# A change to a kernel

A Trainium2 kernel in raw Bass. Each change is traced through the code before it is run; then its result is given, and at the end why.

## The inputs

From the reference program:

~~~python
D_MODEL = 1024
BATCH = 1
SEQ = 256
DEPTH = 1
SSD_EXPAND = 2
SSD_INNER = SSD_EXPAND * D_MODEL
SSD_HEAD_DIM = 64
SSD_HEADS = SSD_INNER // SSD_HEAD_DIM
SSD_GROUPS = 4
SSD_STATE = 128
SSD_CONV = 4
SSD_CHUNK = 128
XBC_WIDTH = SSD_INNER + 2 * SSD_GROUPS * SSD_STATE
DIFF_HEADS = 8
DIFF_HEAD_DIM = D_MODEL // (2 * DIFF_HEADS)
DIFF_V_DIM = 2 * DIFF_HEAD_DIM
DIFF_WIDTH = DIFF_HEADS * DIFF_V_DIM
Q_BLOCK = 128
REL_BUCKETS = 32
REL_MAX_DIST = 128
MEM_LEN = 256
MEM_HEADS = 4
MEM_HEAD_DIM = D_MODEL // MEM_HEADS
N_EXPERTS = 64
TOP_K = 8
N_EXPERT_GROUPS = 8
TOP_GROUPS = 4
EXPERT_FF = 256
SHARED_FF = 256
ROUTED_SCALE = 2.5
DN_ALPHA = (2.0 * DEPTH) ** 0.25
DN_BETA = (8.0 * DEPTH) ** -0.25
NORM_EPS = 1e-5
IN_WIDTH = SSD_INNER + XBC_WIDTH + SSD_HEADS + 3 * DIFF_WIDTH + 2 * D_MODEL
kernel_name = "hybrid_ssd_diffattn_moe_deepnorm"
~~~

The reference program's inputs, by name, type and shape:

~~~text
x: float32 [1, 256, 1024]
mem: float32 [1, 256, 1024]
w_in: float32 [1, 1024, 10272]
conv_w: float32 [1, 4, 3072]
conv_b: float32 [1, 3072]
dt_bias: float32 [1, 32]
a_log: float32 [1, 32]
d_skip: float32 [1, 32]
ssd_norm_g: float32 [1, 2048]
lambda_q1: float32 [1, 64]
lambda_k1: float32 [1, 64]
lambda_q2: float32 [1, 64]
lambda_k2: float32 [1, 64]
subln_g: float32 [1, 128]
rel_bias: float32 [32, 8]
w_ssd_br: float32 [1, 2048, 1024]
w_diff_br: float32 [1, 1024, 1024]
w_mix_out: float32 [1, 1024, 1024]
ln1_g: float32 [1, 1024]
ln1_b: float32 [1, 1024]
w_cq: float32 [1, 1024, 1024]
w_ckv: float32 [1, 1024, 2048]
w_co: float32 [1, 1024, 1024]
ln2_g: float32 [1, 1024]
ln2_b: float32 [1, 1024]
w_router: float32 [1, 1024, 64]
router_bias: float32 [1, 64]
w_exp_gu: float32 [1, 64, 1024, 512]
w_exp_down: float32 [1, 64, 256, 1024]
w_sh_gu: float32 [1, 1024, 512]
w_sh_down: float32 [1, 256, 1024]
ln3_g: float32 [1, 1024]
ln3_b: float32 [1, 1024]
~~~

## The kernel

This version passes the check below. Parts that the changes do not touch are left out, as marked.

~~~python
import math
from contextlib import ExitStack
import numpy as np
import concourse.bass as bass
from concourse import mybir
F32 = mybir.dt.float32
F32R = mybir.dt.float32r
I32 = mybir.dt.int32
ALU = mybir.AluOpType
ACT = mybir.ActivationFunctionType
AX = mybir.AxisListType
P = 128
SEQ = 256
TB = SEQ // P
D = 1024
KB = D // P
INNER = 2048
SSD_HEADS = 32
HEAD = 64
GROUPS = 4
# ... lines 21 to 23 left out
NXB = XBC // P
XS_BLOCKS = INNER // P
DIFF_HEADS = 8
# ... lines 27 to 41 left out
EPS = 1e-5
LAM_INIT = 0.8 - 0.6 * math.exp(0.0)
SUBLN_SCALE = 1.0 - LAM_INIT
MASKED = -1.0e30
TILE = 4096
# ... lines 47 to 70 left out
C_ID, C_TRI, C_STRICT, C_ONES, C_IOTA = 0, 128, 256, 384, 512
# ... lines 72 to 75 left out
C_SSDG = C_CONVB + NXB
C_DSKIP = C_SSDG + XS_BLOCKS
C_SUBLN = C_DSKIP + XS_BLOCKS
# ... lines 79 to 85 left out
def out_index(kind, k=0):
    return OUT0[kind] + k
# ... lines 88 to 92 left out
def layer_kernel(nc, small, rows, lnp, xT_in, memT_in, x_in, wdense, wstream, wshd, out):
    ctx = ExitStack()
    with ctx:
        def sb(name, shape, offset, dt=F32):
            return nc.alloc_sbuf_tensor_at(name, shape, dt, offset=offset)
        def sem(name):
            return ctx.enter_context(nc.semaphore(name))
        KIB = 1024
# ... lines 101 to 115 left out
        exp_alog = tiny("exp_alog", [P, SSD_HEADS])
# ... lines 117 to 155 left out
        G = A + 8 * KIB
        FR = G + 8 * KIB
        E = FR + 8 * KIB
        C = E + 16 * KIB
        Z = C + 16 * KIB
        H = Z + 16 * KIB
        L = H + 16 * KIB
        SL3 = RING0 + 3 * 16 * KIB
        SL4 = SL3 + 16 * KIB
# ... lines 165 to 168 left out
        MEM = RING0 + 40 * KIB
# ... lines 170 to 176 left out
        rel = sb("rel", [P, DIFF_HEADS, SEQ], G)
        rel_flipped = sb("rel_flipped", [P, DIFF_HEADS, SEQ], H)
        ln1 = sb("ln1", [P, 2, D], Z + 8 * KIB)
        ln2 = sb("ln2", [P, 2, D], G)
        v = sb("v", [P, TB, D], FR)
        qT = sb("qT", [P, DIFF_HEADS, SEQ], E)
        kT = sb("kT", [P, DIFF_HEADS, SEQ], E + 8 * KIB)
        oT = qT
        oT_r = (sb("oT_hi", [P, DIFF_HEADS, SEQ], C, F32R), sb("oT_lo", [P, DIFF_HEADS, SEQ], E, F32R))
        xsdt = sb("xsdt", [P, TB, INNER], C)
        sqd = sb("sqd", [P, DIFF_HEADS, SEQ], C)
        xres = sb("xres", [P, TB, D], C + 8 * KIB)
        z = sb("z", [P, XS_BLOCKS, SEQ], Z)
        gt = sb("gt", [P, 2 * KB, SEQ], H)
        xc = sb("xc", [P, NXB, SEQ], SL4)
        yT_r = (sb("yT_hi", [P, XS_BLOCKS, SEQ], Z, F32R), sb("yT_lo", [P, XS_BLOCKS, SEQ], SL4, F32R))
        cbm = sb("cbm", [P, GROUPS, 3 * P], SL4 + XS_BLOCKS * KIB)
        memT = sb("memT", [P, KB, SEQ], MEM)
        memT_r = (sb("memT_hi", [P, KB, SEQ], G, F32R), sb("memT_lo", [P, KB, SEQ], MEM, F32R))
# ... lines 196 to 198 left out
        dec = sb("dec", [P, TB, 4, P], SL3)
        a_tri = [sb(f"a_tri_{n}", [P, TB, 4, P], SL3 + (4 + 7 * i) * KIB, F32R) for i, n in enumerate(("hi", "lo"))]
        bds = sb("bds", [P, 384], SL3)
        PADDED = SEQ + CONV - 1
        xpad = sb("xpad", [P, 4, PADDED], SL3 + 8 * KIB)
        acc = sb("acc", [P, 2, SEQ], SL3 + 8 * KIB + 4160)
# ... lines 205 to 211 stand in the diff
        qcT = sb("qcT", [P, KB, SEQ], Z + 8 * KIB)
        pc = sb("pc", [P, MEM_HEADS, TB, SEQ], H)
        pcT = sb("pcT", [P, MEM_HEADS, TB, SEQ], H + 8 * KIB)
        ocT_r = (sb("ocT_hi", [P, KB, SEQ], A, F32R), sb("ocT_lo", [P, KB, SEQ], Z, F32R))
# ... lines 216 to 253 left out
        W = [ctx.enter_context(nc.psum_tensor(f"work{i}", [P, 512], F32)) for i in range(4)]
        ident = cs[:, C_ID:C_ID + P]
# ... lines 256 to 258 left out
        ones = cs[:, C_ONES:C_ONES + P]
# ... lines 260 to 265 left out
        ssd_g = cs[:, C_SSDG:C_SSDG + XS_BLOCKS]
        d_skip = cs[:, C_DSKIP:C_DSKIP + XS_BLOCKS]
        subln = cs[:, C_SUBLN:C_SUBLN + 1]
# ... lines 269 to 271 left out
        rel_scratch = nc.dram_tensor("rel_scratch", [DIFF_HEADS, 384], F32, kind="Internal").ap()
# ... lines 273 to 293 left out
        seg_mm = sem("seg_mm")
        logit_mm = sem("logit_mm")
        y_mm = sem("y_mm")
        off_mm = sem("off_mm")
# ... lines 298 to 303 stand in the diff
        cav_mm = sem("cav_mm")
        score_mm = sem("score_mm")
        scoreT_mm = sem("scoreT_mm")
        hsT_mm = sem("hsT_mm")
# ... lines 308 to 328 left out
        attnT_cp = sem("attnT_cp")
        av_cp = sem("av_cp")
        z_silu = sem("z_silu")
        squared = sem("squared")
        gate_sig = sem("gate_sig")
        rms_sqrt = sem("rms_sqrt")
# ... lines 335 to 368 left out
        xs_cp = sem("xs_cp")
        amax_done = sem("amax_done")
        masked_dec = sem("masked_dec")
        attn_done = sem("attn_done")
# ... lines 373 to 379 stand in the diff
        ln_var = sem("ln_var")
        ln_done = sem("ln_done")
        cmax_done = sem("cmax_done")
        cprob_done = sem("cprob_done")
# ... lines 384 to 403 left out
        def two_blocks(bank):
            return bank[:].rearrange("p (b s) -> p b s", b=2)
# ... lines 406 to 410 left out
        def _(sp):
# ... lines 412 to 420 left out
            def expert_half(place, x, half):
                cols = slice(half * (TILE // 2), (half + 1) * (TILE // 2))
                sp.dma_start(places[place][half], wstream[x][:, cols]).then_inc(expert_ld[place][half], 16)
# ... lines 424 to 437 left out
            for m in range(RAW_TILES, CHUNK0["cvb"] // 2):
                dense_tile(m)
                if m == 7:
                    sp.wait_ge(rel_cp, 1)
                    sp.dma_start(rel_scratch, bds[0:DIFF_HEADS, :]).then_inc(rel_ld, 16)
                if m == 8:
                    sp.wait_ge(rel_ld, 16)
                    sp.dma_start(rel_flipped[:],
                                 bass.AP(rel_scratch.tensor, 0, [[1, P], [384, DIFF_HEADS], [1, SEQ]])
# ... lines 447 to 449 left out
            for m in range(CHUNK0["cvb"] // 2, CHUNK0["co"] // 2 + RAW_TILES):
# ... lines 451 to 457 left out
            sp.wait_ge(proj_ready, out_index("cvb", 3) + 1)
# ... lines 459 to 497 left out
        def _(pool):
            def decays(i):
                for t in range(TB):
# ... lines 501 to 504 left out
                    for dst, a in zip(a_tri, a_r):
                        nc.gpsimd.tensor_tensor(dst[:, t], tri.unsqueeze(1).to_broadcast([P, 4, P]),
                                                a[:, t, 4 * i:4 * i + 4].bitcast(F32).unsqueeze(2
                                                    ).to_broadcast([P, 4, P]), ALU.mult).then_inc(gdec_done, 1)
# ... lines 509 to 521 left out
            pool.wait_ge(y_mm, XS_BLOCKS // 2)
            pool.wait_ge(off_mm, XS_BLOCKS // 2)
            pool.wait_ge(xend_done, XS_BLOCKS // 2)
            pool.dma_start(xres[:], x_in).then_inc(xres_ld, 16)
            pool.wait_ge(proj_ready, out_index("ssd", KB - 1) + 1)
            pool.dma_start(ln1[:], lnp[0:1].rearrange("a b d -> (a b) d").partition_broadcast(P)).then_inc(ln_ld, 16)
            pool.wait_ge(proj_ready, out_index("cvb", 3) + 1)
# ... lines 529 to 534 left out
            nc.gpsimd.tensor_tensor(xres[:, 1, :], xres[:, 1, :], ln2[:, 1, :], ALU.add).then_inc(norm_pool, 1)
# ... lines 536 to 544 left out
        def _(act):
# ... lines 546 to 560 left out
            def leave_tokens(kind, k, dst, col0=0, then_round=True):
                c = col0 + k // TB * SEQ
                leave(kind, k, dst[:, k % TB, c:c + SEQ], then_round=then_round)
# ... lines 564 to 574 left out
            for b in range(NXB):
# ... lines 576 to 580 left out
                if b == 8:
# ... lines 582 to 584 left out
                    nc.scalar.activation(exp_alog[:], row[:, R_ALOG:R_ALOG + SSD_HEADS], ACT.Exp
# ... lines 586 to 588 left out
            for h in range(DIFF_HEADS):
# ... lines 590 to 603 left out
            for k in range(8):
                leave_tokens("v", k, v)
            for i in range(8):
# ... lines 607 to 618 left out
                for j in range(2):
                    leave(kind, k0 + j, dst[:, k0 + j, :])
                    if i == 7:
                        act.wait_ge(memT_ld, 16)
                        nc.scalar.activation(memT_r[0][:, 4 * j:4 * j + 4, :], memT[:, 4 * j:4 * j + 4, :], ACT.Copy
                                             ).then_inc(mem_rounded, 1)
                act.wait_ge(off_mm, i + 1)
                if i >= 1:
                    act.wait_ge(y_done, i)
# ... lines 628 to 632 left out
                nc.scalar.activation(attnT[:], W[0][:, 0:384], ACT.Copy).then_inc(attnT_cp, 1)
# ... lines 634 to 636 left out
                nc.scalar.activation(oT[:, i, :], W[1][:, 0:SEQ], ACT.Copy).then_inc(av_cp, 1)
                round_chunks(out_index(kind, k0 + 3))
            def squares_of_y(g):
                act.wait_ge(yz_done, g + 1)
                nc.scalar.activation(z[:, 4 * g:4 * g + 4, :], xc[:, 4 * g:4 * g + 4, :], ACT.Square
                                     ).then_inc(squared, 1)
            act.wait_ge(av_cp, DIFF_HEADS)
            for k in range(4):
                nc.scalar.activation(sqd[:, 2 * k:2 * k + 2, :], oT[:, 2 * k:2 * k + 2, :], ACT.Square
                                     ).then_inc(squared, 1)
            act.wait_ge(act_took, taken_count(out_index("z", 15)))
# ... lines 648 to 662 stand in the diff
                                     ).then_inc(oT_rounded, 1)
            leave_tokens("cv", 0, vc)
            leave_tokens("cv", 1, vc)
# ... lines 666 to 673 stand in the diff
                round_chunks(out_index("diff", (g + 2) % 4))
            for g in range(GROUPS):
                act.wait_ge(yT_done, 4 * g + 4)
                nc.scalar.activation(yT_r[0][:, 4 * g:4 * g + 4, :], xc[:, 4 * g:4 * g + 4, :], ACT.Copy
                                     ).then_inc(yT_rounded, 1)
                round_chunks(out_index("diff", 4 + g))
            for k in range(KB):
# ... lines 681 to 686 stand in the diff
                for t in range(TB):
                    act.wait_ge(ln_var, TB * which + t + 1)
                    nc.scalar.activation(rstd[:, t:t + 1], rvar[:, t:t + 1], ACT.Sqrt).then_inc(ln_sqrt, 1)
            def turned(dst, t):
                for k in (2 * t, 2 * t + 1):
                    act.wait_ge(xt_mm, k + 1)
                    nc.scalar.activation(dst[:, 4 * (k % 2):4 * (k % 2) + 4, k // 2 * P:(k // 2 + 1) * P],
# ... lines 694 to 701 stand in the diff
            leave_tokens("cvb", 3, vc, 512)
            for k in range(KB):
                leave("cq", k, qcT[:, k, :], scale=(D // MEM_HEADS) ** -0.5)
            for h in range(MEM_HEADS):
# ... lines 706 to 711 left out
                act.wait_ge(cpT_mm, h + 1)
                nc.scalar.activation(pcT[:, h], W[h][:].rearrange("p (k q) -> p k q", k=2), ACT.Copy
                                     ).then_inc(cpT_cp, 1)
            for h in range(MEM_HEADS):
# ... lines 716 to 721 stand in the diff
            for t in range(TB):
                act.wait_ge(xt_mm, 4 + 2 * t + 1)
                for k in range(4):
                    nc.scalar.activation(x2T[:, k, t * P:(t + 1) * P], W[2 * t][:, k * P:(k + 1) * P], ACT.Identity,
# ... lines 726 to 745 left out
            nc.scalar.activation(ident_r[:], ident, ACT.Copy).then_inc(hsT_cp, 1)
# ... lines 747 to 784 left out
            nc.scalar.activation(rstd[:, 0:1], rvar[:, 0:1], ACT.Sqrt).then_inc(ln_sqrt, 1)
# ... lines 786 to 791 left out
            step(nc.scalar.activation(half_square[:, 1:2], half_square[:, 1:2], ACT.Copy, scale=1.0 / D, bias=EPS))
            nc.scalar.activation(half_var[:, 0:1], half_square[:, 0:1], ACT.Sqrt, scale=1.0 / D,
                                 bias=half_square[:, 1:2]).then_inc(ln_sqrt, 1)
        @block.vector
        def _(ve):
            steps = [0]
            def link(ins):
                steps[0] += 1
                ins.then_inc(dve, 1)
                ve.wait_ge(dve, steps[0])
            tt = nc.vector.tensor_tensor
            ts = nc.vector.tensor_scalar
            stt = nc.vector.scalar_tensor_tensor
            split = [N_PLAIN]
            def chunk_rests(n):
                while split[0] < N_SPLIT and (split[0] < ROUNDED or DONE[split[0] - ROUNDED] <= n + 1):
                    q = split[0]
                    ve.wait_ge(w_rounded, q + 1 - N_PLAIN)
                    tt(w_lo[:, q % 6, :], raw[:, q % 6, :], w_hi[:, q % ROUNDED, :].bitcast(F32), ALU.subtract
                       ).then_inc(w_rest, 1)
                    split[0] += 1
# ... lines 813 to 819 left out
            def small_parameters():
                ve.wait_ge(small_in, 48)
                ve.wait_ge(rel_mm, 1)
                nc.vector.tensor_copy(bds[0:DIFF_HEADS, :], W[0][0:DIFF_HEADS, 0:384]).then_inc(rel_cp, 1)
                for k in range(2):
                    q = R_LAM + 128 * k
                    link(tt(lam_tmp[:], row[:, q:q + 64], row[:, q + 64:q + 128], ALU.mult))
                    nc.vector.tensor_reduce(lam_d[:, k:k + 1], lam_tmp[:], AX.X, ALU.add).then_inc(lam_dots, 1)
# ... lines 828 to 864 left out
            for c in (11, 9, 7, 5, 3, 1):
                link(tt(e, e, s2, ALU.mult))
                link(ts(e, e, 1.0 / c, None, ALU.add))
            chunk_rests(out_index("q", 2))
            link(tt(e, e, s, ALU.mult))
            link(ts(u, u, 0.0, None, ALU.max))
            link(stt(dt_v[:], e, 2.0, u, ALU.mult, ALU.add))
            tt(a_v[:], dt_v[:], exp_alog[:].unsqueeze(1).to_broadcast([P, TB, SSD_HEADS]), ALU.mult
# ... lines 873 to 877 left out
            chunk_rests(out_index("k", 6))
            ve.wait_ge(cb_mm, GROUPS)
            for g in range(GROUPS):
                bank = W[(1 + g) % 4]
                tt(cbm[:, g].rearrange("p (a l) -> p a l", a=3)[:, 0:3:2, :],
                   bank[:, 0:384].rearrange("p (a l) -> p a l", a=3)[:, 0:3:2, :],
                   tri.unsqueeze(1).to_broadcast([P, 2, P]), ALU.mult).then_inc(cb_cp, 1)
                nc.vector.tensor_copy(cbm[:, g, P:2 * P], bank[:, P:2 * P]).then_inc(cb_cp, 1)
            for k in range(8):
                t, quad = k // 4, k % 4
                if quad == 0:
                    chunk_rests(out_index("k", 7) if t == 0 else out_index("v", 0))
                ve.wait_ge(xs_mm, k + 1)
                tt(xsdt[:, t, quad * 512:(quad + 1) * 512].rearrange("p (h e) -> p h e", h=8),
                   W[(1 + k) % 4][:].rearrange("p (h e) -> p h e", h=8),
                   dt_v[:, t, quad * 8:(quad + 1) * 8].unsqueeze(2).to_broadcast([P, 8, HEAD]), ALU.mult
                   ).then_inc(xs_cp, 1)
            chunk_rests(out_index("v", 5))
            ve.wait_ge(flip_cp, 4)
            for i in range(8):
# ... lines 898 to 900 left out
                for m in range(2):
                    o = m * 384
                    for c, (o2, w, r0) in enumerate(((0, P, P), (P, SEQ, 0))):
                        ins = nc.vector.tensor_tensor_reduce(
                            lg[:, o + o2:o + o2 + w], W[m][:, o2:o2 + w], rel[:, i, r0:r0 + w], 1.0, -3.0e38,
                            ALU.add, ALU.max, a_max[:, 2 * m + c:2 * m + c + 1])
                        link(ins)
                ts(a_neg[:], a_max[:], -1.0, None, ALU.mult).then_inc(amax_done, 1)
                for t in range(TB):
                    ve.wait_ge(seg_exp, 2 * i + t + 1)
                    tt(dec[:, t], dec[:, t],
                       cbm[:, i // 2, 2 * t * P:(2 * t + 1) * P].unsqueeze(1).to_broadcast([P, 4, P]), ALU.mult
                       ).then_inc(masked_dec, 1)
                n = out_index("z", 4 * i)
                chunk_rests(n - 1)
                ve.wait_ge(prob_exp, 4 * i + 4)
                link(nc.vector.reciprocal(a_rcp[:], a_sum[:]))
                link(ts(a_rcp[:, 2:4], a_rcp[:, 2:4], neg_lam[:, 0:1], None, ALU.mult))
                ts(lg[:, 384:512], lg[:, 384:512], a_rcp[:, 2:3], None, ALU.mult)
                link(ts(lg[:, 512:768], lg[:, 512:768], a_rcp[:, 3:4], None, ALU.mult))
                stt(attn[:, 0:P], lg[:, 0:P], a_rcp[:, 0:1], lg[:, 384:512], ALU.mult, ALU.add)
                stt(attn[:, P:384], lg[:, P:384], a_rcp[:, 1:2], lg[:, 512:768], ALU.mult, ALU.add
                    ).then_inc(attn_done, 1)
                if i == 7:
                    for g in range(2):
                        ve.wait_ge(mem_rounded, g + 1)
                        tt(memT_r[1][:, 4 * g:4 * g + 4, :], memT[:, 4 * g:4 * g + 4, :],
                           memT_r[0][:, 4 * g:4 * g + 4, :].bitcast(F32), ALU.subtract).then_inc(mem_rest, 1)
                chunk_rests(n)
                ve.wait_ge(y_mm, i + 1)
                for j in range(2):
                    b = 2 * i + j
                    link(stt(xc[:, b, :], xc[:, b, :], d_skip[:, b:b + 1], W[2][:, j * SEQ:(j + 1) * SEQ],
                             ALU.mult, ALU.add))
                ve.wait_ge(fac_exp, i + 1)
                link(tt(yo[:], W[3][:, 0:SEQ].rearrange("p (b l) -> p b l", b=2), fac[:], ALU.mult))
                tt(xc[:, 2 * i:2 * i + 2, P:SEQ], xc[:, 2 * i:2 * i + 2, P:SEQ], yo[:], ALU.add).then_inc(y_done, 1)
                chunk_rests(n + 1)
            chunk_rests(out_index("gate", 15))
            for g in range(GROUPS):
                ve.wait_ge(z_silu, g + 1)
                ve.wait_ge(y_done, 2 * g + 2)
# ... lines 943 to 983 stand in the diff
                ve.wait_ge(proj_ready, n + 1)
                ve.wait_ge(gate_sig, k // 4 + 1)
                tt(mixT[:, k, :], S[n % 4][:, 0:SEQ], gt[:, KB + k, :], ALU.mult).then_inc(dve_took, 1)
                if k < GROUPS - 1:
                    scale_y(k + 1)
                if k >= GROUPS:
                    g = k - GROUPS
                    ve.wait_ge(yT_rounded, g + 1)
                    tt(yT_r[1][:, 4 * g:4 * g + 4, :], xc[:, 4 * g:4 * g + 4, :],
                       yT_r[0][:, 4 * g:4 * g + 4, :].bitcast(F32), ALU.subtract).then_inc(yT_rest, 1)
                chunk_rests(n)
            for k in range(KB):
# ... lines 996 to 1000 left out
                tt(mixT[:, k, :], mixT[:, k, :], gt[:, k, :], ALU.add).then_inc(mix_done, 1)
# ... lines 1002 to 1004 left out
                chunk_rests(n)
            def variance(t, pieces):
                link(nc.vector.bn_aggr(mv[:, t, :], bn[:, t, 0:pieces].rearrange("p c s -> p (c s)")))
                ts(neg_mean[:, t:t + 1], mv[:, t, 0:1], -1.0, None, ALU.mult)
                link(ts(rvar[:, t:t + 1], mv[:, t, 1:2], EPS, None, ALU.add))
                nc.vector.reciprocal(rvar[:, t:t + 1], rvar[:, t:t + 1]).then_inc(ln_var, 1)
            def add_output(kind, before_last=None):
                for k in range(8):
# ... lines 1013 to 1018 left out
                    stt(part, part, ALPHA, S[n % 4][:, 0:SEQ], ALU.mult, ALU.add).then_inc(dve_took, 1)
                    ve.wait_ge(dve_took, taken_count(n))
                    ins = nc.vector.bn_stats(bn[:, t, c, :], part)
                    if c == 3:
                        link(ins)
                        variance(t, 4)
                    chunk_rests(n)
# ... lines 1026 to 1045 stand in the diff
                part = (slice(None), slice(4 * (k % 2), 4 * (k % 2) + 4), slice(k // 2 * P, (k // 2 + 1) * P))
                tt(x1T_r[1][part], W[k][:].rearrange("p (b t) -> p b t", b=4), x1T_r[0][part].bitcast(F32),
                   ALU.subtract).then_inc(xt_rest, 1)
                if k == 1:
                    chunk_rests(out_index("cvb", 1))
            chunk_rests(out_index("cvb", 3))
            chunk_rests(out_index("cq", 7))
            def cross_probabilities(h):
                ve.wait_ge(cprob_exp, TB * h + TB)
                link(nc.vector.reciprocal(c_rcp[:, h, :], c_sum[:, h, :]))
                for t in range(TB):
                    ts(pc[:, h, t, :], pc[:, h, t, :], c_rcp[:, h, t:t + 1], None, ALU.mult).then_inc(cprob_done, 1)
# ... lines 1058 to 1071 left out
            for t in range(TB):
                ve.wait_ge(xt_mm, 4 + 2 * t + 2)
                for k in range(4, KB):
                    ts(x2T[:, k, t * P:(t + 1) * P], W[2 * t + 1][:, (k - 4) * P:(k - 3) * P], ln2_g[:, k:k + 1],
                       ln2_b[:, k:k + 1], ALU.mult, ALU.add).then_inc(x2T_dve, 1)
# ... lines 1077 to 1085 left out
            link(tt(choice[:], turned_scores, row[:, R_RB:R_RB + EXPERTS].unsqueeze(1).to_broadcast([P, TB, EXPERTS]),
                    ALU.add))
# ... lines 1088 to 1092 left out
            link(tt(gsc[:], max8[:, :, :, 0], max8[:, :, :, 1], ALU.add))
            other = gsc[:].unsqueeze(2).to_broadcast([P, TB, EGROUPS, EGROUPS])
            own = gsc[:].unsqueeze(3).to_broadcast([P, TB, EGROUPS, EGROUPS])
# ... lines 1096 to 1099 left out
            link(tt(gcmp[:], gcmp[:], geq[:], ALU.add))
            link(nc.vector.tensor_reduce(goff[:], gcmp[:], AX.X, ALU.add))
            link(ts(gmask[:], goff[:], TOP_GROUPS - 0.5, None, ALU.is_lt))
            link(ts(goff[:], gmask[:], -MASKED, MASKED, ALU.mult, ALU.add))
            for t in range(TB):
                by_group = masked[:, t].rearrange("p (g e) -> p g e", g=EGROUPS)
                link(tt(by_group, choice[:, t].rearrange("p (g e) -> p g e", g=EGROUPS),
                        gmask[:, t].unsqueeze(2).to_broadcast([P, EGROUPS, 8]), ALU.mult))
                link(tt(by_group, by_group, goff[:, t].unsqueeze(2).to_broadcast([P, EGROUPS, 8]), ALU.add))
# ... lines 1109 to 1111 left out
            ts(sel[:], choice[:], -MASKED, None, ALU.is_gt).then_inc(sel_done, 1)
            ve.wait_ge(sel_done, 1)
            link(tt(gates_e[:], scores[:], sel[:], ALU.mult))
            link(nc.vector.tensor_reduce(w_sum[:], gates_e[:], AX.X, ALU.add))
            link(nc.vector.reciprocal(w_rcp[:], w_sum[:]))
            for t in range(TB):
                link(ts(gates_e[:, t, :], gates_e[:, t, :], w_rcp[:, t:t + 1], ROUTED_SCALE, ALU.mult, ALU.mult))
# ... lines 1119 to 1129 left out
            tt(zero_r[:], ones, ones, ALU.subtract).then_inc(onehot_done, 1)
# ... lines 1131 to 1150 left out
            cur, width = 0, 1
            while width < EXTRA:
# ... lines 1153 to 1155 left out
                cur, width = 1 - cur, 2 * width
# ... lines 1157 to 1219 left out
            for t in range(TB):
                if t:
                    ve.wait_ge(ln_sqrt, 2 * TB + 2)
                for c in range(2):
                    cols = slice(c * 512, (c + 1) * 512)
# ... lines 1225 to 1234 left out
        def _(pe):
            mm = nc.tensor.matmul
# ... lines 1237 to 1268 left out
            def token_major(kind, k, act_r, midway=None, ready=None):
                n = out_index(kind, k)
                q, t = CHUNK0[kind] + k // TB * 2, k % TB
                bank_free(n)
                if t == 0:
                    chunk_here(q)
                    chunk_here(q + 1)
                for kb in range(KB):
                    if kb == 4 and midway is not None:
                        midway()
                    if ready is not None:
                        pe.wait_ge(ready[0], kb // ready[1] + 1)
                    rows, cols = slice(t * P, (t + 1) * P), kb % 4
                    if q < N_SPLIT:
                        w_h, w_l = chunk(q + kb // 4, SEQ)
                        parts = ((act_r[0], w_h), (act_r[1], w_h), (act_r[0], w_l))
                    else:
                        parts = ((act_r, raw[:, (q + kb // 4) % 6, :].rearrange("p (k c) -> p k c", c=SEQ)),)
                    for j, (a, w) in enumerate(parts):
                        last = mm(S[n % 4][:, 0:SEQ], a[:, kb, rows], w[:, cols, :], start=(kb + j == 0),
                                  stop=(kb == KB - 1 and j == len(parts) - 1))
                last.then_inc(proj_ready, 1)
# ... lines 1291 to 1320 left out
            for k in range(4):
                mm(W[k][:], flip, rel_flipped[:, 2 * k:2 * k + 2, :], start=True, stop=True).then_inc(flip_mm, 1)
            feature_major("k", 6, xT_r)
            pe.wait_ge(flip_cp, 4)
            mm(W[0][:, 0:SSD_HEADS], strict, a_v[:, 0, :], start=True, stop=True).then_inc(end_mm, 1)
            pe.wait_ge(conv_silu, NXB)
            for g in range(GROUPS):
                if g == 3:
                    pe.wait_ge(small_exp, 4)
                bank = W[(1 + g) % 4]
                bT, cT = xc[:, XS_BLOCKS + g, :], xc[:, XS_BLOCKS + GROUPS + g, :]
                mm(bank[:, 0:SEQ], bT[:, 0:P], cT, start=True, stop=True)
                mm(bank[:, SEQ:384], bT[:, P:SEQ], cT[:, P:SEQ], start=True, stop=True).then_inc(cb_mm, 1)
            feature_major("k", 7, xT_r)
            for k in range(8):
                t, quad = k // 4, k % 4
                if k == 4:
                    token_major("v", 0, xT_r)
# ... lines 1339 to 1342 left out
                for j in range(4):
                    last = nc.tensor.transpose(W[(1 + k) % 4][:, j * P:(j + 1) * P],
                                               xc[:, 4 * quad + j, t * P:(t + 1) * P], ident)
                last.then_inc(xs_mm, 1)
            for k in range(1, 8):
                token_major("v", k, xT_r)
            for i in range(8):
                for t in range(TB):
# ... lines 1351 to 1353 left out
                    else:
                        pe.wait_ge(y_done, i)
                    for j in range(2):
                        last = mm(W[2 + t][:], strict_r[:], a_tri[j][:, t].rearrange("p h l -> p (h l)"),
                                  start=(j == 0), stop=(j == 1))
                    last.then_inc(seg_mm, 1)
                if i >= 1:
                    pe.wait_ge(attnT_cp, i)
                    pe.wait_ge(av_cp, i)
                if i == 0:
                    pe.wait_ge(act_took, taken_count(out_index("k", 7)))
                for q0, q1 in ((0, P), (P, SEQ)):
                    for m in range(2):
                        r = slice(HEAD * m, HEAD * m + HEAD)
                        last = mm(W[m][:, q0:q0 + q1], qT[r, i, q0:q1], kT[r, i, 0:q1], start=True, stop=True)
# ... lines 1369 to 1374 left out
                for j in range(2):
                    for t in range(TB):
                        for h in range(2):
                            c = 256 * i + P * j + HEAD * h
                            last = mm(W[2][HEAD * h:HEAD * h + HEAD, j * SEQ + t * P:j * SEQ + (t + 1) * P],
# ... lines 1380 to 1382 left out
                for j in range(2):
                    mm(W[3][:, j * P:(j + 1) * P], xend[:, 2 * j:2 * j + 2, :].rearrange("p h e -> p (h e)"),
                       cbm[:, i // 2, P:2 * P], start=True, stop=True)
                for j in range(2):
                    for h in range(2):
                        a_h = a_v[:, 1, 4 * i + 2 * j + h:4 * i + 2 * j + h + 1].to_broadcast([P, HEAD])
                        last = mm(W[3][HEAD * h:HEAD * h + HEAD, SEQ + j * P:SEQ + (j + 1) * P], a_h, tri,
# ... lines 1390 to 1392 left out
                for j in range(3):
                    last = nc.tensor.transpose(W[0][:, j * P:(j + 1) * P], attn[:, j * P:(j + 1) * P], ident)
# ... lines 1395 to 1398 left out
                    pe.wait_ge(act_took, taken_count(out_index("v", 7)))
                pe.wait_ge(attnT_cp, i + 1)
                mm(W[1][:, 0:SEQ], v[:, 0, i * P:(i + 1) * P], attnT[:, 0:SEQ], start=True, stop=False,
# ... lines 1402 to 1431 stand in the diff
                feature_major("ssd", k, yT_r, chunks=2, ready=(yT_rest, 0) if k == 0 else None)
            for k in range(8):
                token_major("mix", k, mixT_r, ready=(mixT_rest, 1) if k == 0 else None)
            def turn(t):
                for c in range(2):
                    for j in range(4):
                        last = nc.tensor.transpose(W[2 * t + c][:, j * P:(j + 1) * P],
# ... lines 1439 to 1448 stand in the diff
            token_major("cvb", 3, memT_r)
            for k in range(KB):
                feature_major("cq", k, x1T_r, ready=(xt_rest, 2) if k == 0 else None)
            for h in range(MEM_HEADS):
                pe.wait_ge(act_took, taken_count(out_index("cq", 2 * h + 1)))
                for t in range(TB):
                    for c in range(2):
                        last = mm(W[h][:, t * SEQ:(t + 1) * SEQ], qcT[:, 2 * h + c, t * P:(t + 1) * P],
                                  kcT[:, 2 * h + c, :], start=(c == 0), stop=(c == 1))
                last.then_inc(clog_mm, 1)
            for h in range(MEM_HEADS):
                pe.wait_ge(cprob_done, TB * (h + 1))
                for kb in range(2):
                    for t in range(TB):
                        last = nc.tensor.transpose(W[h][:, kb * SEQ + t * P:kb * SEQ + (t + 1) * P],
                                                   pc[:, h, t, kb * P:(kb + 1) * P], ident)
                last.then_inc(cpT_mm, 1)
            for h in range(MEM_HEADS):
                pe.wait_ge(cpT_cp, h + 1)
                for c in range(2):
                    for kb in range(2):
                        last = mm(W[h][:, c * SEQ:(c + 1) * SEQ], vc[:, kb, (2 * h + c) * P:(2 * h + c + 1) * P],
                                  pcT[:, h, kb, :], start=(kb == 0), stop=(kb == 1))
                last.then_inc(cav_mm, 1)
            for k in range(8):
                token_major("co", k, ocT_r, ready=(cav_rest, 2) if k == 0 else None)
# ... lines 1475 to 1481 left out
            for kb in range(KB):
                last = mm(W[0][0:EXPERTS, 0:SEQ], w_router[:, kb, :], x2T[:, kb, :], start=(kb == 0),
                          stop=(kb == KB - 1))
            last.then_inc(score_mm, 1)
            def turn_scores():
                pe.wait_ge(score_sig, 1)
                for t in range(TB):
                    last = nc.tensor.transpose(W[0][:, SEQ + t * EXPERTS:SEQ + (t + 1) * EXPERTS],
                                               scoresT[0:EXPERTS, t * P:(t + 1) * P], ident[0:EXPERTS, 0:EXPERTS])
                last.then_inc(scoreT_mm, 1)
            token_major("sh", 0, x2T, midway=turn_scores)
            token_major("sh", 1, x2T)
            token_major("sh", 2, x2T)
            pe.wait_ge(sel_done, 1)
            mm(W[2][:, 0:EXPERTS], tri, sel[:, 0, :], start=True, stop=True)
            mm(W[2][:, EXPERTS:2 * EXPERTS], ones, sel[:, 0, :], start=True, stop=False)
            mm(W[2][:, EXPERTS:2 * EXPERTS], tri, sel[:, 1, :], start=False, stop=True)
            mm(W[2][:, 2 * EXPERTS:3 * EXPERTS], ones, sel[:, 0, :], start=True, stop=False)
            mm(W[2][:, 2 * EXPERTS:3 * EXPERTS], ones, sel[:, 1, :], start=False, stop=True).then_inc(rank_mm, 1)
            token_major("sh", 3, x2T)
            def turn_shared(t):
                pe.wait_ge(sh_done, t + 1)
                for c in range(2):
                    last = nc.tensor.transpose(W[1][:, t * SEQ + c * P:t * SEQ + (c + 1) * P],
                                               hh[:, c * P:(c + 1) * P], ident)
                last.then_inc(hsT_mm, 1)
            def gather(block, bank, buf, done):
                parts = [(x, t) for t in range(TB) for x in (x2h, x2l)]
                for b in range(2):
                    for k, (x, t) in enumerate(parts):
                        last = mm(bank[:, b * SEQ:(b + 1) * SEQ], x[:, t, (block + b) * P:(block + b + 1) * P],
# ... lines 1513 to 1585 left out
            def expert_pairs(i):
                for jj in range(ROUND):
                    buf, col = jj // 2 % 2, (jj % 2) * P
# ... lines 1589 to 1679 left out
    def tiles(w, cols, kbs=KB):
# ... lines 1681 to 1731 left out
~~~

## The check

Each version is built for the chip and then run in the instruction-level simulator with its race detector on. The run must end, and the outputs must be finite and agree with the reference within bounds. A version can fail by a data race, a semaphore race, a deadlock, NaN or inf, wrong values, a read of memory that it has not written, or a refusal by the build. The simulator fills memory that was never written with NaN and refuses most reads of bytes that still belong to an earlier tile.

## Change 1, to the kernel above

~~~diff
--- before.py
+++ after.py
@@ -205,7 +205,8 @@
         fac = sb("fac", [P, 2, P], SL3 + 8 * KIB)
         yo = sb("yo", [P, 2, P], SL3 + 9 * KIB)
         xend = sb("xend", [P, 4, HEAD], SL3 + 10 * KIB)
-        rms = sb("rms", [P, 8, 512], SL3)
+        rms = sb("rms", [P, 2 * DIFF_HEADS + 2 * GROUPS], SL3)
+        rms_cols = (slice(0, 2 * DIFF_HEADS), slice(2 * DIFF_HEADS, 2 * DIFF_HEADS + 2 * GROUPS))
         kcT = sb("kcT", [P, KB, SEQ], E + 8 * KIB)
         vc = sb("vc", [P, TB, D], FR)
         x1T_r = (sb("x1T_hi", [P, KB, SEQ], A, F32R), sb("x1T_lo", [P, KB, SEQ], Z, F32R))
@@ -298,6 +299,7 @@
         attnT_mm = sem("attnT_mm")
         av_mm = sem("av_mm")
         ssq_mm = sem("ssq_mm")
+        rms_mm = sem("rms_mm")
         xt_mm = sem("xt_mm")
         clog_mm = sem("clog_mm")
         cpT_mm = sem("cpT_mm")
@@ -373,7 +375,6 @@
         y_done = sem("y_done")
         yz_done = sem("yz_done")
         rms_rcp = sem("rms_rcp")
-        ssq_took = sem("ssq_took")
         yT_done = sem("yT_done")
         oT_done = sem("oT_done")
         mix_done = sem("mix_done")
@@ -648,15 +649,15 @@
             for g in range(GROUPS):
                 nc.scalar.activation(z[:, 4 * g:4 * g + 4, :], z[:, 4 * g:4 * g + 4, :], ACT.Silu).then_inc(z_silu, 1)
                 leave("ck", g, kcT[:, g, :])
+            def root(branch):
+                cols = rms_cols[branch]
+                act.wait_ge(rms_rcp, branch + 1)
+                nc.scalar.activation(rms[:, cols], rms[:, cols], ACT.Sqrt).then_inc(rms_sqrt, 1)
             for k in range(GROUPS):
                 squares_of_y(k)
                 leave("ck", GROUPS + k, kcT[:, GROUPS + k, :])
-            def root(k):
-                w = 512 if k < GROUPS else SEQ
-                act.wait_ge(rms_rcp, k + 1)
-                nc.scalar.activation(rms[:, k, 0:w], rms[:, k, 0:w], ACT.Sqrt).then_inc(rms_sqrt, 1)
-            for k in range(GROUPS):
-                root(k)
+                if k == 0:
+                    root(0)
             for g in range(2):
                 act.wait_ge(oT_done, 4 * g + 4)
                 nc.scalar.activation(oT_r[0][:, 4 * g:4 * g + 4, :], oT[:, 4 * g:4 * g + 4, :], ACT.Copy
@@ -666,8 +667,7 @@
             leave_tokens("cv", 2, vc)
             leave_tokens("cv", 3, vc)
             act.wait_ge(act_took, taken_count(out_index("gate", 15)))
-            for k in range(GROUPS):
-                root(GROUPS + k)
+            root(1)
             for g in (2, 3, 0, 1):
                 nc.scalar.activation(gt[:, 4 * g:4 * g + 4, :], gt[:, 4 * g:4 * g + 4, :], ACT.Sigmoid
                                      ).then_inc(gate_sig, 1)
@@ -681,6 +681,7 @@
                 act.wait_ge(mix_done, k + 1)
                 nc.scalar.activation(mixT_r[0][:, k, :], mixT[:, k, :], ACT.Copy).then_inc(mixT_rounded, 1)
                 round_chunks(out_index("ssd", k))
+            nc.scalar.activation(exp_alog[:, 0:1], ones[:, 0:1], ACT.Sqrt)
             for k in range(8):
                 round_chunks(out_index("mix", k))
             def norm_sqrt(which):
@@ -694,8 +695,8 @@
                                          W[k][:].rearrange("p (b t) -> p b t", b=4), ACT.Copy).then_inc(xt_cp, 1)
             norm_sqrt(0)
             leave_tokens("cvb", 0, vc, 512)
+            leave_tokens("cvb", 1, vc, 512)
             turned(x1T_r[0], 0)
-            leave_tokens("cvb", 1, vc, 512)
             leave_tokens("cvb", 2, vc, 512, then_round=False)
             turned(x1T_r[0], 1)
             round_chunks(out_index("cvb", 2))
@@ -716,6 +717,7 @@
                 act.wait_ge(cav_mm, h + 1)
                 nc.scalar.activation(ocT_r[0][:, 2 * h:2 * h + 2, :], W[h][:].rearrange("p (k q) -> p k q", k=2), ACT.Copy
                                      ).then_inc(cav_cp, 1)
+            nc.scalar.activation(exp_alog[:, 0:1], ones[:, 0:1], ACT.Sqrt)
             for k in range(8):
                 round_chunks(out_index("co", k))
             norm_sqrt(1)
@@ -943,41 +945,34 @@
                 tt(xc[:, 4 * g:4 * g + 4, :], xc[:, 4 * g:4 * g + 4, :], z[:, 4 * g:4 * g + 4, :], ALU.mult
                    ).then_inc(yz_done, 1)
                 chunk_rests(out_index("ck", g))
-            def mean_squares(k):
-                w, width, factor = (512, P, SUBLN_SCALE ** 2) if k < GROUPS else (SEQ, INNER // GROUPS, 1.0)
-                ve.wait_ge(ssq_mm, k + 1)
-                ts(rms[:, k, 0:w], W[k % 4][:, 0:w], 1.0 / width / factor, EPS / factor, ALU.mult, ALU.add
-                   ).then_inc(ssq_took, 1)
-            def invert(k):
-                w = 512 if k < GROUPS else SEQ
-                ve.wait_ge(ssq_took, k + 1)
-                nc.vector.reciprocal(rms[:, k, 0:w], rms[:, k, 0:w]).then_inc(rms_rcp, 1)
+            def inverse_rms(branch):
+                width, factor = ((P, SUBLN_SCALE ** 2), (INNER // GROUPS, 1.0))[branch]
+                cols = rms_cols[branch]
+                ve.wait_ge(ssq_mm, branch + 1)
+                link(ts(rms[:, cols], W[branch][:, cols], 1.0 / width / factor, EPS / factor, ALU.mult, ALU.add))
+                nc.vector.reciprocal(rms[:, cols], rms[:, cols]).then_inc(rms_rcp, 1)
+            inverse_rms(0)
+            chunk_rests(out_index("ck", 5))
             for k in range(GROUPS):
-                mean_squares(k)
-            for k in range(GROUPS):
-                invert(k)
-                chunk_rests(out_index("ck", 4 + k))
-            for k in range(GROUPS):
-                ve.wait_ge(rms_sqrt, k + 1)
+                ve.wait_ge(rms_mm, k + 1)
                 for j in range(2):
                     h = 2 * k + j
-                    stt(oT[:, h, :], oT[:, h, :], subln, rms[:, k, j * SEQ:(j + 1) * SEQ], ALU.mult, ALU.mult
+                    stt(oT[:, h, :], oT[:, h, :], subln, W[(k + 1) % 4][:, j * SEQ:(j + 1) * SEQ], ALU.mult, ALU.mult
                         ).then_inc(oT_done, 1)
+            chunk_rests(out_index("ck", 7))
             for g in range(2):
                 ve.wait_ge(oT_rounded, g + 1)
                 tt(oT_r[1][:, 4 * g:4 * g + 4, :], oT[:, 4 * g:4 * g + 4, :],
                    oT_r[0][:, 4 * g:4 * g + 4, :].bitcast(F32), ALU.subtract).then_inc(oT_rest, 1)
             chunk_rests(out_index("cv", 1))
-            for k in range(GROUPS):
-                mean_squares(GROUPS + k)
-                invert(GROUPS + k)
+            inverse_rms(1)
             chunk_rests(out_index("cv", 3))
             ve.wait_ge(yz_done, GROUPS)
             def scale_y(g):
-                ve.wait_ge(rms_sqrt, GROUPS + g + 1)
+                ve.wait_ge(rms_mm, GROUPS + g + 1)
                 for b in range(4 * g, 4 * g + 4):
-                    stt(xc[:, b, :], xc[:, b, :], ssd_g[:, b:b + 1], rms[:, GROUPS + g, 0:SEQ], ALU.mult, ALU.mult
-                        ).then_inc(yT_done, 1)
+                    stt(xc[:, b, :], xc[:, b, :], ssd_g[:, b:b + 1], W[2 + g // 2][:, g % 2 * SEQ:(g % 2 + 1) * SEQ],
+                        ALU.mult, ALU.mult).then_inc(yT_done, 1)
             scale_y(0)
             for k in range(KB):
                 n = out_index("diff", k)
@@ -1026,20 +1021,23 @@
             def normalise(which, t):
                 ve.wait_ge(ln_sqrt, TB * which + t + 1)
                 return ts(xres[:, t, :], xres[:, t, :], mv[:, t, 0:1], rstd[:, t:t + 1], ALU.subtract, ALU.mult)
-            def normalise_in_two(t, weights):
+            def subtract_mean(t, weights):
                 link(stt(xres[:, t, :], xres[:, t, :], neg_mean[:, t:t + 1], weights[:, 0, :], ALU.add, ALU.mult))
+            def scale_and_bias(t, weights):
                 ve.wait_ge(ln_sqrt, t + 1)
                 stt(xres[:, t, :], xres[:, t, :], rstd[:, t:t + 1], weights[:, 1, :], ALU.mult, ALU.add
                     ).then_inc(ln_done, 1)
             def first_norm_begun():
                 ve.wait_ge(ln_ld, 16)
-                normalise_in_two(0, ln1)
+                subtract_mean(0, ln1)
             def gain_bias(t, weights):
                 link(tt(xres[:, t, :], xres[:, t, :], weights[:, 0, :], ALU.mult))
                 tt(xres[:, t, :], xres[:, t, :], weights[:, 1, :], ALU.add).then_inc(ln_done, 1)
             ve.wait_ge(xres_ld, 16)
             add_output("mix", before_last=first_norm_begun)
-            normalise_in_two(1, ln1)
+            scale_and_bias(0, ln1)
+            subtract_mean(1, ln1)
+            scale_and_bias(1, ln1)
             chunk_rests(out_index("cvb", 0))
             for k in range(4):
                 ve.wait_ge(xt_cp, k + 1)
@@ -1402,30 +1400,50 @@
                    skip_group_check=True)
                 mm(W[1][:, P:SEQ], v[:, 1, i * P:(i + 1) * P], attnT[:, SEQ:384], start=False, stop=True,
                    skip_group_check=True).then_inc(av_mm, 1)
-            def sums_of_squares(k):
-                pe.wait_ge(squared, k + 1)
-                if k < GROUPS:
-                    if k == 0:
-                        pe.wait_ge(attnT_cp, 8)
-                        pe.wait_ge(av_cp, 8)
-                        pe.wait_ge(y_done, 8)
-                    last = mm(W[k][:], ones, sqd[:, 2 * k:2 * k + 2, :], start=True, stop=True)
+            def sums_of_squares(branch):
+                if branch == 0:
+                    pe.wait_ge(squared, GROUPS)
+                    pe.wait_ge(attnT_cp, 8)
+                    for h in range(DIFF_HEADS):
+                        for t in range(TB):
+                            last = mm(W[0][:, TB * h + t:TB * h + t + 1], sqd[:, h, t * P:(t + 1) * P], ones[:, 0:1],
+                                      start=True, stop=True)
                 else:
-                    g = k - GROUPS
-                    pe.wait_ge(ssq_took, g + 1)
-                    for j in range(4):
-                        last = mm(W[g][:, 0:SEQ], ones, z[:, 4 * g + j, :], start=(j == 0), stop=(j == 3))
+                    pe.wait_ge(squared, 2 * GROUPS)
+                    pe.wait_ge(oT_done, 2)
+                    for g in range(GROUPS):
+                        for t in range(TB):
+                            c = 2 * DIFF_HEADS + TB * g + t
+                            for j in range(4):
+                                last = mm(W[1][:, c:c + 1], z[:, 4 * g + j, t * P:(t + 1) * P], ones[:, 0:1],
+                                          start=(j == 0), stop=(j == 3))
                 last.then_inc(ssq_mm, 1)
+            def spread(bank, col, c):
+                for t in range(TB):
+                    last = mm(bank[:, col + t * P:col + (t + 1) * P], rms[:, c + t:c + t + 1].to_broadcast([P, P]), ident,
+                              start=True, stop=True)
+                return last
             pe.wait_ge(mem_rest, 2)
             for k in range(8):
                 feature_major("ck", k, memT_r)
                 if k == 3:
-                    for g in range(GROUPS):
-                        sums_of_squares(g)
-            for g in range(GROUPS):
-                sums_of_squares(GROUPS + g)
+                    sums_of_squares(0)
+                if k == 5:
+                    pe.wait_ge(rms_sqrt, 1)
+                    pe.wait_ge(av_cp, 8)
+                    pe.wait_ge(y_done, 8)
+                    for h in range(DIFF_HEADS):
+                        last = spread(W[(h // 2 + 1) % 4], h % 2 * SEQ, TB * h)
+                        if h % 2:
+                            last.then_inc(rms_mm, 1)
+            sums_of_squares(1)
             for k in range(4):
                 token_major("cv", k, memT_r)
+                if k == 1:
+                    pe.wait_ge(rms_sqrt, 2)
+                    pe.wait_ge(oT_done, 6)
+                    for g in range(GROUPS):
+                        spread(W[2 + g // 2], g % 2 * SEQ, 2 * DIFF_HEADS + TB * g).then_inc(rms_mm, 1)
             for k in range(KB):
                 feature_major("diff", k, oT_r, ready=(oT_rest, 0) if k == 0 else None)
             for k in range(KB):
@@ -1439,10 +1457,10 @@
                                                    xres[:, t, (4 * c + j) * P:(4 * c + j + 1) * P], ident)
                     last.then_inc(xt_mm, 1)
             token_major("cvb", 0, memT_r)
-            pe.wait_ge(rms_rcp, 2 * GROUPS)
+            token_major("cvb", 1, memT_r)
+            pe.wait_ge(yT_done, XS_BLOCKS)
             pe.wait_ge(ln_done, 1)
             turn(0)
-            token_major("cvb", 1, memT_r)
             token_major("cvb", 2, memT_r)
             pe.wait_ge(ln_done, 2)
             turn(1)
~~~

### Trace

1. The hunks in order.
- `rms` shrinks from [P, 8, 512] to [P, 24] at SL3; `rms_cols` gives columns 0:16 and 16:24.
- Semaphore `rms_mm` is added and `ssq_took` is removed.
- ACT: `root(branch)` replaces eight roots. `root(0)` follows the leave of ck 4; `root(1)` follows the leaves of cv 2 and cv 3.
- ACT: two small Sqrt activations write `exp_alog[:, 0:1]` from `ones`. The leave of cvb 1 moves ahead of `turned(x1T_r[0], 0)`.
- DVE: `inverse_rms(branch)` reads W[0] or W[1]. The oT and xc scalings read W banks after `rms_mm`.
- DVE: `normalise_in_two` is split into two functions.
- PE: sums of squares become one-column matmuls into W[0] and W[1]. `spread` broadcasts rms into banks, after ck 5 and after cv 1.
- PE: cvb 1 moves before `turn(0)`, and `yT_done` replaces `rms_rcp` there.

2. Sizes and arithmetic of `rms`. It has 24 floats, 96 bytes per partition, inside the range the old one held. The first sum gives out[m, 0] = sum over p of `sqd[p, h, t*P+m]`, stored in column 2h+t. h=0 uses columns 0 and 1, h=4 uses 8 and 9, h=7 uses 14 and 15. Branch 1 uses c = 16 + 2g + t: 16 and 17 for g=0, 22 and 23 for g=3. `inverse_rms` reads `W[branch][:, cols]` with the same columns. Width and factor match the old `mean_squares`, so the values hold.

3. Is `spread` right and legal? lhsT is `rms[:, c+t:c+t+1].to_broadcast([P, P])` and rhs is `ident`, so out[m, n] = rms[n, c+t], the token's factor on every partition. A broadcast stationary operand already occurs as `a_h`. The scalings take one PSUM input (a W slice) and one SBUF input, which respects the PSUM page's limit of one PSUM tensor input for VectorE. Legal.

4. Do start flags destroy anything? As the Trainium skill's PSUM page states, a start clears bits over the bank, not data. In W[0] every column is a complete group. In W[1] each column's j=0..3 runs without another group between. Nothing is lost.

5. Bank reuse for branch 0. `sums_of_squares(0)` waits `squared` 4 (the four sqd squares come first on ACT) and `attnT_cp` 8, the last read of W[0]. DVE reads W[0] after `ssq_mm` 1, links, inverts and gives `rms_rcp` 1. ACT gives `rms_sqrt` 1. After ck 5, PE waits for `rms_sqrt` 1, `av_cp` 8 and `y_done` 8, and writes W[1], W[2], W[3], W[0] in that order. `av_cp` frees W[1], `y_done` frees W[2] and W[3] (DVE had waited `fac_exp`), and the root chain frees W[0]. DVE waits `rms_mm` k+1 and reads W[(k+1)%4]: k=0 W[1], k=2 W[3], k=3 W[0]. Matched.

6. Can the branch 0 order block? PE ck 4 and ck 5 precede its wait for `rms_sqrt` 1. ACT reaches `root(0)` after `squares_of_y(0)` and the leave of ck 4, which PE has computed. `rms_rcp` 1 needs `ssq_mm` 1, given after ck 3. DVE `chunk_rests(out_index("ck", 5))` comes after `inverse_rms(0)` and needs ACT's rounding up to ck 5, whose product PE issues before its wait. This branch proceeds.

7. Branch 1, the sums. `sums_of_squares(1)` stands after ck 7 and waits `squared` 8 and `oT_done` 2. The fourth `squares_of_y` comes before ACT's leave of ck 7, and `yz_done` 4 is given before `inverse_rms(0)`. `oT_done` 2 means heads 0 and 1 have left W[1], so the write is ordered. `ssq_mm` reaches 2.

8. Branch 1, the spread. PE code:
`token_major("cv", k, memT_r)`, then `if k == 1: pe.wait_ge(rms_sqrt, 2)`.
k=0 and k=1 issue cv 0 and cv 1. PE then stops until `rms_sqrt` is 2; cv 2 (k=2) and cv 3 (k=3) come later in its stream. Who gives the second increment? `rms_sqrt` is incremented only in `root`; the layer norms use `ln_sqrt`. `root(0)` gives 1, `root(1)` gives 2.

9. Where does ACT issue `root(1)`? The order is: oT rounding; `leave_tokens("cv", 0, vc)`; `leave_tokens("cv", 1, vc)`; `leave_tokens("cv", 2, vc)`; `leave_tokens("cv", 3, vc)`; the wait `act_wait_ge` on `act_took` for gate 15; `root(1)`. The wait line in the code is `act.wait_ge(act_took, taken_count(out_index("gate", 15)))`. The body of `leave` is left out. It copies projection output n from its S bank into dst, so it must await PE's `proj_ready` for n, as DVE's printed `ve.wait_ge(proj_ready, n + 1)` does. For cv 2 that count comes only from the `last.then_inc(proj_ready, 1)` of cv 2.

10. This closes a cycle. ACT is in the leave of cv 2, waiting for PE to compute cv 2. PE is before cv 2, waiting for `rms_sqrt` 2, which is behind that leave on ACT. Can another engine break it? DVE's `inverse_rms(1)` gives `rms_rcp` 2 after `ssq_mm` 2, but that only readies `root(1)`; ACT's stream is in order and does not reach it. DVE itself continues until `scale_y(0)` waits for `rms_mm` 5, or earlier in `chunk_rests(out_index("cv", 3))`. No other engine increments `rms_sqrt` or issues the cv 2 matmuls. In the old version PE had no wait for the second roots before cv 2 and cv 3, so the same ACT order was harmless there.

11. Correction to step 9's quotation: the first rendering of the wait as `act_wait_ge` is not code; the quoted `act.wait_ge(...)` line is the one printed. It was satisfied long before by earlier gate leaves and plays no part.

12. Remaining places. The writes to `exp_alog[:, 0:1]` come long after DVE's use for `a_v`, whose results PE first read before the attention loop. `scale_y` reads W[2 + g//2] at g%2*SEQ, matching the second spread; `oT_done` 6 covers heads up to 5, so W[2] and W[3] would be free. PE cvb 1 before `turn(0)` agrees with ACT's leave of cvb 1 before `turned`. `turn(0)` waits `yT_done` 16, which covers reads of W[2] and W[3]. `ln_done` 1 follows `scale_and_bias(0, ln1)` on `ln_sqrt` 1, and DVE does not need cvb 1 before it. These hold.

13. Weighing. No race or bad value appears before the cv stage. The wait in step 8 cannot be met on any schedule, since both streams are fixed. The forecast is a deadlock: PE after cv 1 on `rms_sqrt` 2, ACT in the leave of cv 2 on the projection count. The main unseen part is the text of `leave`, whose wait for its product is needed for any correct run.

Verdict before the run: it deadlocks (chance of passing: 3 in 100).

### Result

The version deadlocked.

~~~text
DeadlockException: Deadlock detected!
simulate(): machine quiescent with 9 timeline(s) still parked — deadlock:
  Core 0: PE waits for ACT, ACT waits for PE.
  The program has branches, so an instruction said to be still to come may never run.
  Core 0: PE is stuck at I-6560 (EventSemaphore, just before kernel.py:1423): rms_sqrt (Sem180) is 1 and must be >= 2. ACT I-1676 (Activation, kernel.py:655) would add 1, but comes 7 instructions after I-1665, where ACT is stuck.
  Core 0: ACT is stuck at I-1665 (Activation, kernel.py:559): proj_ready (Sem132) is 90 and must be >= 91. PE I-6595 (Matmult, kernel.py:1286) would add 1, but comes 33 instructions after I-6560, where PE is stuck; 49 more instructions would add to it.
  Core 0: SP is stuck at I-294 (DMACopy, kernel.py:417): proj_ready (Sem132) is 90 and must be >= 92. PE I-6595 (Matmult, kernel.py:1286) would add 1, but comes 33 instructions after I-6560, where PE is stuck; 49 more instructions would add to it.
  Core 0: DVE is stuck at I-2967 (TensorTensor, kernel.py:812): w_rounded (Sem162) is 92 and must be >= 93. ACT I-1670 (Activation, kernel.py:554) would add 1, but comes 3 instructions after I-1665, where ACT is stuck; 49 more instructions would add to it.
  Core 0: PL is stuck at I-924 (DMACopy, kernel.py:528): proj_ready (Sem132) is 90 and must be >= 108. PE I-6595 (M
~~~

## Trying a fix

Steps 8 to 10 found this. PE I-6560 holds `rms_sqrt` 1 of 2 before cv 2; ACT I-1665 holds `proj_ready` 90 of 91, and root's I-1676 follows. The other printed waits trail them. A repair must place the second spread after cv 3, matching ACT's order.

~~~diff
--- before.py
+++ after.py
@@ -1440,5 +1440,5 @@
             for k in range(4):
                 token_major("cv", k, memT_r)
-                if k == 1:
+                if k == 3:
                     pe.wait_ge(rms_sqrt, 2)
                     pe.wait_ge(oT_done, 6)
~~~

PE now issues cv 2 and cv 3 first, so ACT can leave both and reach `root(1)`. Its `rms_rcp` 2 needs only `ssq_mm` 2, given before cv 0, and DVE's earlier rests. Counts, banks and columns stay the same, and `scale_y(0)` still gets `rms_mm` 5 before diff 0. The remaining risk is a later fault that the deadlock hid, such as in the moved cvb 1 or the shared SL3 bytes; neither shows one in the printed code. Chance of passing: 89 in 100.

The patched version failed with a data race.

~~~text
PsumBankConflict: PSUM bank conflict (core 0): DVE READ(work2) and the earlier PE WRITE(work2) both use PSUM bank 6, partitions 0-31, and nothing orders them: the earlier instruction is PE instruction #2536 and engine DVE is only synchronized with PE instructions through #2534. Two engines may not access one 2048-byte PSUM bank within the same 32-partition quadrant at the same time, reads included and whether or not their bytes overlap (here partitions 0-127 on PE and 0-127 on DVE): the bank is one single-ported RAM per partition and the hardware does not arbitrate. On trn2 the NEFF runs to completion and NRT reports TRAINIUM_NC_ERROR_TYPE_PSUM_COLLISION (NRT_EXEC_COMPLETED_WITH_ERR, code 1004), a colliding read can return corrupted data and a colliding Activation or DVE write is mostly dropped; measured for every pairing of a PE write, an Activation read or write and a DVE read or write in one block, clean across quadrants and across banks. Order the two with a semaphore wait, or put them on different banks. (neuron-cc's scheduler fences such pairs, in a pass concourse does not run;
~~~

### A second try, on top of the first

The first deadlock is gone; a race that it hid now shows. DVE reads `work2`, that is W[2], in bank 6 while it knows PE only through #2534; PE #2536 writes there. The second spread puts g=0 and g=1 into W[2], g=2 and g=3 into W[3], with two matmuls and one `rms_mm` increment per group. The change's `scale_y(0)` waits for `rms_mm` 5, given by g=0's last matmul, then reads W[2] while g=1's pair still writes its other half. `scale_y(2)` has the same slip on W[3] at 7. The columns are disjoint, but the bank is shared. A repair must wait for the bank's last group: 6 for g=0 and 1, 8 for g=2 and 3. The first spread counts after odd heads, once a bank is full, so it needs nothing.

~~~diff
--- before.py
+++ after.py
@@ -970,5 +970,5 @@
             ve.wait_ge(yz_done, GROUPS)
             def scale_y(g):
-                ve.wait_ge(rms_mm, GROUPS + g + 1)
+                ve.wait_ge(rms_mm, GROUPS + 2 * (g // 2) + 2)
                 for b in range(4 * g, 4 * g + 4):
                     stt(xc[:, b, :], xc[:, b, :], ssd_g[:, b:b + 1], W[2 + g // 2][:, g % 2 * SEQ:(g % 2 + 1) * SEQ],
~~~

Before each read DVE now waits for every spread matmul into that bank: 6 covers W[2] and 8 covers W[3]. PE gives counts 5 to 8 without waiting between them, so no cycle arises, and the total of 8 is reached. `turn` takes W[2] and W[3] again only after `yT_done` 16. The remaining risk is a later fault in code not yet run, such as the moved cvb 1 or a left-out reader; the printed waits show none. Chance of passing: 86 in 100.

The patched version passed the check.

The pass confirms both edits together in the simulator; the patched version was not run on a chip. It cures the cycle and the collision, but gives up the spread before cv 2. Try 1's "must place" is too strict: by the printed lines `root(1)` could likely move ahead of cv 2's leave instead. Try 2's "that it hid" is likely false, as try 1's move opened the race. "`scale_y(2)` has the same slip" is false: DVE's wait for diff 1 covers it. So try 2's "A repair must wait" is too strict as well: only `scale_y(0)` needed a later count, and different banks would also do, as the message says.

## Why change 1 failed

The rule for the first fault comes from the code: each stream reaches its waits in order, so two waits whose increments each lie behind the other never end. Before the change PE had no wait for the second roots ahead of cv 2 and cv 3.

A chip would hang too: the Trainium skill's page on debugging hangs names unsatisfiable semaphore waits as a cause.

The second fault likely came with the first repair. With the spread before cv 2, `chunk_rests(out_index("cv", 3))` likely made DVE wait, through ACT's rounding, for a product that PE issues after the whole spread. After cv 3 that order is gone, and one group's count does not cover the next group's writes to the bank. The rule is in the Trainium skill's PSUM page: guard by bank and quadrant, not by address. `scale_y(1)` to `scale_y(3)` each follow DVE's wait for a diff product issued after the spread, so `scale_y(0)` alone was exposed. Before the change `scale_y` read `rms` in SBUF.

The trace in hindsight. The forecast was right. Steps 8 to 10 decided it. Step 9 is false where it writes "`act_wait_ge`"; the line is `act.wait_ge(act_took, ...)`, as step 11 corrects.

Step 9 inferred the wait inside `leave` from left-out lines; ACT's wait on `proj_ready` confirms it. Step 11's claim that the gate 15 wait was already met also rests on left-out lines. Step 10 left open where DVE stops: the message puts it in the subtraction of `chunk_rests`, likely the call for cv 3.

Step 12 matches the columns of `scale_y` but does not ask whether `rms_mm` 5 covers the whole bank. In the change's own order the wait for cv 3's chunks likely covered it; the first try's move took that cover away. The patched version's pass supports steps 2 to 7 in the simulator.

To carry over. When a change adds a wait on one engine, find the increment it needs and check that nothing which must come before that increment, on any engine, waits for work that stands behind the new wait. When a repair moves PSUM writes, check again what orders each access by another engine against every one of those writes to the same bank and quadrant.
